# A change to a kernel

A Trainium2 kernel in Tile. Each change is traced through the code before it is run; then its result is given, and at the end why.

## The inputs

From the reference program:

~~~python
D_MODEL = 2048
BATCH = 1
SEQ = 256
DEPTH = 1
D_MIX = D_MODEL
D_LRU = D_MIX // 2
D_RET = D_MIX - D_LRU
LRU_BLOCKS = 8
LRU_BLOCK_W = D_LRU // LRU_BLOCKS
CONV_W = 4
LRU_C = 8.0
RET_HEADS = 8
RET_HD = D_RET // RET_HEADS
CHUNK = 128
ROPE_BASE = 10000.0
D_FF = ((8 * D_MODEL + 3 * 256 - 1) // (3 * 256)) * 256
EPS = 1e-6
SPLITS = (D_LRU, 2 * D_LRU, 2 * D_LRU + D_RET, 2 * D_LRU + 2 * D_RET, 2 * D_LRU + 3 * D_RET)
D_IN = 2 * D_LRU + 4 * D_RET
kernel_name = "hymba_rglru_retention_hybrid"
_drawn_inputs = setup_inputs
def setup_inputs(seed: int = 0) -> dict:
    key = jax.random.key(seed)
    ks = jax.random.split(key, 20)
    f32 = jnp.float32
    def nrm(k, shape, scale):
        return jax.random.normal(k, shape, f32) * scale
    u = jax.random.uniform(ks[8], (DEPTH, D_LRU), f32, 0.9, 0.999)
    s = u ** (1.0 / LRU_C)
    lru_lambda = jnp.log(s) - jnp.log1p(-s)
    return {
        "x": nrm(ks[0], (BATCH, SEQ, D_MODEL), 1.0),
        "ln1_w": 1.0 + nrm(ks[1], (DEPTH, D_MODEL), 0.02),
        "w_in": nrm(ks[2], (DEPTH, D_MODEL, D_IN), D_MODEL ** -0.5),
        "conv_w": nrm(ks[3], (DEPTH, CONV_W, D_LRU), CONV_W ** -0.5),
        "conv_b": nrm(ks[4], (DEPTH, D_LRU), 0.01),
        "gate_a_w": nrm(ks[5], (DEPTH, LRU_BLOCKS, LRU_BLOCK_W, LRU_BLOCK_W), LRU_BLOCK_W ** -0.5),
        "gate_a_b": nrm(ks[6], (DEPTH, D_LRU), 0.01),
        "gate_x_w": nrm(ks[7], (DEPTH, LRU_BLOCKS, LRU_BLOCK_W, LRU_BLOCK_W), LRU_BLOCK_W ** -0.5),
        "gate_x_b": nrm(ks[9], (DEPTH, D_LRU), 0.01),
        "lru_lambda": lru_lambda,
        "ret_gn_w": 1.0 + nrm(ks[10], (DEPTH, D_RET), 0.02),
        "w_out": nrm(ks[11], (DEPTH, D_MIX, D_MODEL), D_MIX ** -0.5),
        "ln2_w": 1.0 + nrm(ks[12], (DEPTH, D_MODEL), 0.02),
        "w_ffn_gate": nrm(ks[13], (DEPTH, D_MODEL, D_FF), D_MODEL ** -0.5),
        "w_ffn_up": nrm(ks[14], (DEPTH, D_MODEL, D_FF), D_MODEL ** -0.5),
        "w_ffn_down": nrm(ks[15], (DEPTH, D_FF, D_MODEL), D_FF ** -0.5),
        "final_norm_w": 1.0 + nrm(ks[16], (D_MODEL,), 0.02),
    }
def setup_inputs(seed=0):
    import zlib
    import numpy as np
    out = dict(_drawn_inputs(seed))
    spreads = {}
    factors = {'ln1_w': 2.929,
     'conv_b': 9.048,
     'gate_a_b': 64.0,
     'gate_x_b': 64.0,
     'ret_gn_w': 6.952,
     'ln2_w': 4.275,
     'final_norm_w': 8.456}
    for name, (base, spread) in spreads.items():
        noise = np.random.default_rng([zlib.crc32(name.encode()), seed]).standard_normal(out[name].shape)
        drawn = base * np.exp(spread * noise) if base else spread * noise
        out[name] = __import__('jax').numpy.asarray(drawn.astype(out[name].dtype))
    for name, factor in factors.items():
        out[name] = (out[name] * factor).astype(out[name].dtype)
    return out
~~~

## The kernel

This version passes the check below. Parts that the changes do not touch are left out, as marked.

~~~python
import math
from contextlib import ExitStack
import concourse.bass as bass
import concourse.tile as tile
from concourse import mybir
from concourse._compat import with_exitstack
F32 = mybir.dt.float32
F32R = mybir.dt.float32r
AF = mybir.ActivationFunctionType
ALU = mybir.AluOpType
PSUM = bass.MemoryType.PSUM
P = 128
D = 2048
S = 256
KT = D // P
DFF = 5632
FT = DFF // P
NLRU = 8
NH = 8
EPS = 1e-6
TINY = 1e-30
C_LN1, C_LN2, C_CW, C_CB, C_BA, C_BX, C_LAM, C_GN = 0, 16, 32, 64, 72, 80, 88, 96
N_SMALL = 104
SUMMED = 2
@with_exitstack
def tile_hymba_layer(ctx: ExitStack, tc: tile.TileContext, A: dict, out: bass.AP):
    nc = tc.nc
    v, act, pool, pe = nc.vector, nc.scalar, nc.gpsimd, nc.tensor
    cpool = ctx.enter_context(tc.tile_pool(name="consts", bufs=1))
    apool = ctx.enter_context(tc.tile_pool(name="acts", bufs=54))
    xpool = ctx.enter_context(tc.tile_pool(name="resid", bufs=10))
    rpool = ctx.enter_context(tc.tile_pool(name="raw", bufs=7))
    wpool = ctx.enter_context(tc.tile_pool(name="split", bufs=4))
    tpool = ctx.enter_context(tc.tile_pool(name="tmp", bufs=8))
    epool = ctx.enter_context(tc.tile_pool(name="conv", bufs=2))
    pmm = ctx.enter_context(tc.tile_pool(name="pmm", bufs=4, space=PSUM))
    paux = ctx.enter_context(tc.tile_pool(name="paux", bufs=4, space=PSUM))
    counter = [0]
    def nm(s):
        counter[0] += 1
        return f"{s}_{counter[0]}"
    def act_tile(name, dt=F32):
        return apool.tile([P, 512], dt, tag="act", name=nm(name))
    def tmp(name):
        return tpool.tile([P, S], F32, tag="tmp", name=nm(name))
    def bank(name):
        return pmm.tile([P, 512], F32, tag="mm", name=nm(name))
    def aux(name):
        return paux.tile([P, 512], F32, tag="aux", name=nm(name))
    xt = []
    for i in range(KT // 2):
        xt.append(xpool.tile([P, 512], F32, tag="xh", name=f"x_{i}"))
    small = cpool.tile([P, N_SMALL], F32, name="small")
    def xs(k):
        return xt[k // 2][:, (k % 2) * S : (k % 2) * S + S]
    ident = cpool.tile([P, P], F32, name="ident")
    ones = cpool.tile([P, P], F32, name="ones")
    eps_t = cpool.tile([P, 1], F32, name="eps_t")
    v.memset(ones, 1.0)
    v.memset(eps_t, EPS)
    warm = cpool.tile([P, 1], F32, name="warm")
    act.activation(out=warm, in_=eps_t, func=AF.Tanh)
    ps_warm = aux("warm")
    for _ in range(9):
        pe.matmul(ps_warm[:, :P], ones, ones, start=True, stop=True)
    def col(c):
        return small[:, c : c + 1]
    def split(dst_h, dst_l, src):
        act.copy(out=dst_h, in_=src)
        v.tensor_tensor(out=dst_l, in0=src, in1=dst_h.bitcast(F32), op=ALU.subtract)
    class Unit:
        def __init__(self, src, pieces=1, before=None, after=None):
            self.src, self.pieces, self.before, self.after = src, pieces, before, after
            self.h, self.l = [], []
        def load(self, j):
            raw = rpool.tile([P, 1024], F32, tag="raw", name=nm("raw"))
            h = wpool.tile([P, 1024], F32R, tag="wh", name=nm("wh"))
            l = wpool.tile([P, 1024], F32R, tag="wl", name=nm("wl"))
            n = 1024 // self.pieces
            for p in range(self.pieces):
                o = p * n
                nc.sync.dma_start(out=raw[:, o : o + n], in_=self.src[:, j * 1024 + o : j * 1024 + o + n])
                if self.before:
                    self.before(j * self.pieces + p)
            for p in range(self.pieces):
                o = p * n
                split(h[:, o : o + n], l[:, o : o + n], raw[:, o : o + n])
                if self.after:
                    self.after(j * self.pieces + p)
            self.h.append(h)
            self.l.append(l)
        def part(self, k, w, c0, cw):
            o = k * w + c0
            j, o = o // 1024, o % 1024
            return self.h[j][:, o : o + cw], self.l[j][:, o : o + cw]
    halfway = []
    program = []
    def mm_fm(ps, wh, wl, hl, first, last):
        pe.matmul(ps, wh, hl, start=first, stop=False)
        pe.matmul(ps[:, :S], wl, hl[:, :S], start=False, stop=last)
    def mm_fm1(ps, wh, wl, hl, first, last):
        pe.matmul(ps, wh, hl[:, :S], start=first, stop=False)
        pe.matmul(ps, wh, hl[:, S:], start=False, stop=False)
        pe.matmul(ps, wl, hl[:, :S], start=False, stop=last)
    def mm_tm(ps, hl, t, wh, wl, first, last):
        if isinstance(hl, tuple):
            h, l, o = hl
            ah, al = h[:, o + t * P : o + t * P + P], l[:, o + t * P : o + t * P + P]
        else:
            ah, al = hl[:, t * P : t * P + P], hl[:, S + t * P : S + t * P + P]
        pe.matmul(ps, ah, wh, start=first, stop=False)
        pe.matmul(ps, ah, wl, start=False, stop=False)
        pe.matmul(ps, al, wh, start=False, stop=last)
    def halves(ps, dst):
        act.copy(out=dst, in_=ps[:, S : 2 * S])
        v.tensor_tensor(out=dst, in0=ps[:, :S], in1=dst, op=ALU.add)
    def fm_tile(unit, acts, order, post, one=False, room=bank):
        def run():
            ps = room("fm")
            for n, k in enumerate(order):
                if n == 8 and halfway:
                    halfway.pop()()
                wh, wl = unit.part(k, P, 0, P)
                if one:
                    mm_fm1(ps[:, :S], wh, wl, acts[k], n == 0, n == len(order) - 1)
                else:
                    mm_fm(ps, wh, wl, acts[k], n == 0, n == len(order) - 1)
            post(ps)
        program.append(([unit], run))
    def tm_block(units, acts, post, together=1, split=()):
        pieces = [(0, 0, 512)] + [(1, c0, cw) for c0, cw in split or [(0, 512)]]
        ps = {}
        def mm(unit, i, k, piece):
            t, c0, cw = piece
            wh, wl = unit.part(k, 512, c0, cw)
            first, last = i == 0 and k == 0, i == len(units) - 1 and k == 3
            mm_tm(ps[piece][:, c0 : c0 + cw], acts(4 * i + k), t, wh, wl, first, last)
        def chunk(first, group):
            def run():
                if first == 0:
                    for piece in pieces:
                        ps[piece] = bank("tm")
                its = [(unit, first + n, k) for n, unit in enumerate(group) for k in range(4)]
                if first + len(group) < len(units):
                    for it in its:
                        for piece in pieces:
                            mm(*it, piece)
                    return
                for piece in pieces:
                    for it in its:
                        mm(*it, piece)
                    t, c0, cw = piece
                    post(t, ps[piece], c0, cw)
            return run
        n = len(units) - together
        for i in range(n):
            program.append(([units[i]], chunk(i, [units[i]])))
        program.append((units[n:], chunk(n, units[n:])))
    later = []
    def defer(steps, f):
        later.append([steps, f])
    def tick():
        due = []
        for e in later:
            e[0] -= 1
        due = [e for e in later if e[0] <= 0]
        for e in due:
            later.remove(e)
        for e in due:
            e[1]()
    def rsqrt_small(dst, var, scale, n):
        t0 = cpool.tile([P, n], F32, name=nm("rs0"))
        t1 = cpool.tile([P, n], F32, name=nm("rs1"))
        act.activation(out=t1, in_=var, func=AF.Sqrt, scale=scale, bias=eps_t)
        v.tensor_scalar(out=t0, in0=var, scalar1=scale, scalar2=EPS, op0=ALU.mult, op1=ALU.add)
        v.reciprocal(out=t1, in_=t1)
        v.tensor_tensor(out=t0, in0=t0, in1=t1, op=ALU.mult)
        v.tensor_tensor(out=t0, in0=t0, in1=t1, op=ALU.mult)
        v.tensor_scalar(out=t0, in0=t0, scalar1=-0.5, scalar2=1.5, op0=ALU.mult, op1=ALU.add)
        v.tensor_tensor(out=dst, in0=t0, in1=t1, op=ALU.mult)
    def rms_scale(sumsq, r_tok, r_bc, then=None):
        ps = aux("rms")
# ... lines 183 to 190 left out
        def spread():
            ps2 = aux("rmsb")
            pe.matmul(ps2[:, :S], ones, dg, start=True, stop=True)
            act.copy(out=r_bc, in_=ps2[:, :S])
            if then:
                then()
        halfway.append(spread)
    r1_tok = cpool.tile([P, 2], F32, name="r1_tok")
    r1 = cpool.tile([P, S], F32, name="r1")
    r2_tok = cpool.tile([P, 2], F32, name="r2_tok")
    sumsq = cpool.tile([P, 512], F32, name="sumsq")
# ... lines 202 to 219 left out
    c2 = cpool.tile([P, NLRU], F32, name="c2")
# ... lines 221 to 225 left out
    def pair(lst, n, name):
        if lst[n // 2] is None:
            lst[n // 2] = act_tile(name)
        return lst[n // 2][:, (n % 2) * S : (n % 2) * S + S]
    def load_gates():
        for i in range(4):
            raw = act_tile("gw")
            nc.sync.dma_start(out=raw, in_=A["gates"][i])
            gw[i] = (act_tile("gh", F32R), act_tile("gl", F32R))
            split(gw[i][0], gw[i][1], raw)
    def lru_decay():
        lam = small[:, C_LAM : C_LAM + NLRU]
        n8 = [P, NLRU]
        al, e, q, s, p = (cpool.tile(n8, F32, name=nm("lam")) for _ in range(5))
# ... lines 240 to 244 left out
        for _ in range(3):
# ... lines 246 to 257 left out
    def lru_in(n, ps):
        xe = epool.tile([P, 260], F32, tag="xe", name=nm("xe"))
        pool.memset(xe[:, 0:3], 0.0)
        v.tensor_tensor(out=xe[:, 3 : 3 + S], in0=ps[:, :S], in1=r1, op=ALU.mult)
        c = pair(xc, n, "xc")
        act.activation(out=c, in_=xe[:, 0:S], func=AF.Identity, scale=col(C_CW + n), bias=col(C_CB + n))
        for tap in range(1, 4):
            v.scalar_tensor_tensor(
                out=c, in0=xe[:, tap : tap + S], scalar=col(C_CW + 8 * tap + n), in1=c, op0=ALU.mult, op1=ALU.add
            )
        xcs[n] = act_tile("xcs", F32R)
        split(xcs[n][:, :S], xcs[n][:, S:], c)
    def lru_gate(n):
        c = pair(xc, n, "xc")
        ps = aux("gate")
# ... lines 273 to 283 left out
    def lru_roots():
        for i in range(4):
            root[i] = act_tile("root")
            act.activation(out=root[i], in_=tt[i], func=AF.Sqrt)
    def lru_scan(n):
        t, s = pair(tt, n, "tt"), pair(root, n, "root")
        p, a, b = tmp("p"), tmp("a"), tmp("b")
        v.scalar_tensor_tensor(out=p, in0=t, scalar=1.0, in1=s, op0=ALU.add, op1=ALU.mult)
        v.reciprocal(out=p, in_=p)
        v.scalar_tensor_tensor(out=a, in0=t, scalar=1.0, in1=s, op0=ALU.subtract, op1=ALU.mult)
        v.scalar_tensor_tensor(out=a, in0=a, scalar=-1.0, in1=p, op0=ALU.mult, op1=ALU.mult)
        act.activation(out=b, in_=s, func=AF.Square)
        v.tensor_tensor(out=b, in0=b, in1=t, op=ALU.add)
        v.tensor_tensor(out=b, in0=b, in1=p, op=ALU.mult)
        v.tensor_tensor(out=b, in0=b, in1=pair(iu, n, "iu"), op=ALU.mult)
        v.tensor_tensor_scan(out=pair(hs, n, "hs"), data0=a, data1=b, initial=0.0, op0=ALU.mult, op1=ALU.add)
    y = [None] * KT
    def lru_out(n, ps):
        g, q = tmp("g"), tmp("q")
        v.tensor_tensor(out=g, in0=ps[:, :S], in1=r1, op=ALU.mult)
        act.activation(out=q, in_=g, func=AF.Square, scale=math.sqrt(0.044715))
        v.scalar_tensor_tensor(out=q, in0=q, scalar=1.0, in1=g, op0=ALU.add, op1=ALU.mult)
        act.activation(out=q, in_=q, func=AF.Tanh, scale=math.sqrt(2.0 / math.pi))
        v.scalar_tensor_tensor(out=g, in0=q, scalar=1.0, in1=g, op0=ALU.add, op1=ALU.mult)
        v.scalar_tensor_tensor(out=g, in0=g, scalar=0.5, in1=pair(hs, n, "hs"), op0=ALU.mult, op1=ALU.mult)
        hl = act_tile("y", F32R)
        split(hl[:, :S], hl[:, S:], g)
        y[n] = hl
    trig = [None]
    cr = cpool.tile([P, S], F32, name="cr")
    sr = cpool.tile([P, S], F32, name="sr")
# ... lines 315 to 319 left out
    def load_ret():
        for h in range(NH):
            decay[h] = act_tile("decay")
            pool.dma_start(out=decay[h][:, :384], in_=A["decay"][h])
    def rope_tables():
        pool.tensor_tensor(out=cr, in0=trig[0][:, :S], in1=r1, op=ALU.mult)
        pool.tensor_tensor(out=sr, in0=trig[0][:, S:], in1=r1, op=ALU.mult)
    half = {}
# ... lines 328 to 330 left out
        half[(which, j, e)] = t
# ... lines 332 to 344 left out
    def v_out(c, t, ps):
        vv[2 * t + c] = act_tile("v")
        act.activation(out=vv[2 * t + c], in_=ps, func=AF.Copy, scale=r1_tok[:, t : t + 1])
    def rg_out(c, t, ps):
        g, s = act_tile("rg"), act_tile("sg")
        act.activation(out=g, in_=ps, func=AF.Copy, scale=r1_tok[:, t : t + 1])
        act.activation(out=s, in_=g, func=AF.Tanh, scale=0.5)
        v.scalar_tensor_tensor(out=s, in0=s, scalar=1.0, in1=g, op0=ALU.add, op1=ALU.mult)
        sg[2 * t + c] = s
    def head(h):
        cs = slice(S * (h % 2), S * (h % 2) + S)
        q, k = qk[("q", h // 2)][:, cs], qk[("k", h // 2)][:, cs]
        ps = aux("sc")
        pe.matmul(ps[:, 0:S], k[:, 0:P], q, start=True, stop=True)
        pe.matmul(ps[:, S : S + P], k[:, P:S], q[:, P:S], start=True, stop=True)
        sc = act_tile("sc")
        v.tensor_tensor(out=sc[:, :384], in0=ps[:, :384], in1=decay[h][:, :384], op=ALU.mult)
        def pv():
            c, o = h // 4, (h % 4) * P
            po = aux("pv")
            v0, v1 = vv[c][:, o : o + P], vv[2 + c][:, o : o + P]
            pe.matmul(po[:, 0:P], sc[:, 0:P], v0, start=True, stop=True)
            pe.matmul(po[:, P : 2 * P], sc[:, P : 2 * P], v0, start=True, stop=False)
            pe.matmul(po[:, P : 2 * P], sc[:, 2 * P : 3 * P], v1, start=False, stop=True)
            for t in range(2):
                if oo[2 * t + c] is None:
                    oo[2 * t + c] = act_tile("o")
                act.copy(out=oo[2 * t + c][:, o : o + P], in_=po[:, t * P : t * P + P])
        defer(1, pv)
    mv = cpool.tile([P, 16, 2], F32, name="mv")
    gr = cpool.tile([P, 16], F32, name="gr")
    gnh = cpool.tile([P, NH], F32, name="gnh")
    def group_norm():
        for t in range(2):
            for h in range(NH):
                o = oo[2 * t + h // 4][:, (h % 4) * P : (h % 4) * P + P]
                st = epool.tile([P, 6], F32, tag="st", name=nm("st"))
                v.bn_stats(out=st, in_=o)
                v.bn_aggr(out=mv[:, 8 * t + h, :], in_=st)
        rsqrt_small(gr, mv[:, :, 1], 1.0, 16)
        v.tensor_scalar(out=gnh, in0=small[:, C_GN : C_GN + NH], scalar1=0.5, scalar2=None, op0=ALU.mult)
    def group_norm_apply(i):
        t, c = i % 2, i // 2
        for h in range(4 * c, 4 * c + 4):
            o = oo[2 * t + c][:, (h % 4) * P : (h % 4) * P + P]
            n = 8 * t + h
            pool.tensor_scalar(
                out=o, in0=o, scalar1=mv[:, n, 0:1], scalar2=gr[:, n : n + 1], op0=ALU.subtract, op1=ALU.mult
            )
        o = oo[2 * t + c]
        pool.tensor_tensor(out=o, in0=o, in1=sg[2 * t + c], op=ALU.mult)
    def ret_y(h):
        ps = aux("yt")
        for t in range(2):
            o = oo[2 * t + h // 4][:, (h % 4) * P : (h % 4) * P + P]
            pe.transpose(ps[:, t * P : t * P + P], o, ident)
        hl = act_tile("y", F32R)
        g = gnh[:, h : h + 1]
        act.activation(out=hl[:, :S], in_=ps[:, :S], func=AF.Copy, scale=g)
        v.scalar_tensor_tensor(
            out=hl[:, S:], in0=ps[:, :S], scalar=g, in1=hl[:, :S].bitcast(F32), op0=ALU.mult, op1=ALU.subtract
        )
        y[NLRU + h] = hl
    hh = [None] * (KT // 2)
    hf = [None]
    class Left:
        names = ("a11", "a21", "a12", "a22", "s1", "s2", "s3", "s4")
        def __init__(self, f, sums):
            self.h, self.l = [act_tile("ah", F32R)], [act_tile("al", F32R)]
            split(self.h[0], self.l[0], f)
            if sums:
                a11, a21, a12, a22 = (f[:, n * P : n * P + P] for n in range(4))
                g = act_tile("s")
                s1, s2, s3, s4 = (g[:, n * P : n * P + P] for n in range(4))
                v.tensor_tensor(out=s1, in0=a22, in1=a21, op=ALU.subtract)
                v.tensor_tensor(out=s2, in0=a11, in1=s1, op=ALU.add)
                v.tensor_tensor(out=s3, in0=a11, in1=a21, op=ALU.subtract)
                v.tensor_tensor(out=s4, in0=a12, in1=s2, op=ALU.subtract)
                self.h.append(act_tile("sh", F32R))
                self.l.append(act_tile("sl", F32R))
                split(self.h[1], self.l[1], g)
        def __getitem__(self, which):
            n = self.names.index(which)
            o = n % 4 * P
            return self.h[n // 4][:, o : o + P], self.l[n // 4][:, o : o + P]
    def out_post(f, ps):
        x = xs(f)
        if f < KT - 2:
            t = act_tile("op")[:, :S]
            halves(ps, t)
            v.tensor_tensor(out=x, in0=x, in1=t, op=ALU.add)
        else:
            v.tensor_tensor(out=x, in0=ps[:, :S], in1=x, op=ALU.add)
        if f % 2 == 0:
            hf[0] = act_tile("hf")
        act.activation(out=hf[0][:, (f % 2) * S : (f % 2) * S + S], in_=x, func=AF.Copy, scale=col(C_LN2 + f))
        if f % 2:
            hh[f // 2] = Left(hf[0], f // 2 < SUMMED)
        sq = sumsq[:, :S] if f == 0 else act_tile("sq")[:, :S]
        act.activation(out=sq, in_=x, func=AF.Square)
        if f:
            v.tensor_tensor(out=sumsq[:, :S], in0=sumsq[:, :S], in1=sq, op=ALU.add)
    r2_half = cpool.tile([P, 2], F32, name="r2_half")
    r2_sq = cpool.tile([P, 2], F32, name="r2_sq")
    def norm2():
        ps = bank("rms")
        for t in range(2):
            pe.matmul(ps[:, 2 * t : 2 * t + 2], sumsq[:, t * P : t * P + P], ones[:, 0:2], start=True, stop=True)
        rsqrt_small(r2_tok, ps[:, 0:4:2], 1.0 / D, 2)
        v.tensor_scalar(out=r2_half, in0=r2_tok, scalar1=0.5, scalar2=None, op0=ALU.mult)
        v.tensor_tensor(out=r2_sq, in0=r2_half, in1=r2_tok, op=ALU.mult)
    htok = {}
    def resid_tok(cb):
        for t in range(2):
            ps = bank("ht")
            for i in range(4):
                pe.transpose(ps[:, i * P : i * P + P], xs(4 * cb + i)[:, t * P : t * P + P], ident)
            htok[(cb, t)] = xpool.tile([P, 512], F32, tag="xh", name=nm("htok"))
            act.copy(out=htok[(cb, t)], in_=ps)
    NB = DFF // 512
    ff = [None] * (FT // 2)
    ffh = [None] * (FT // 2)
    ffl = [None] * (FT // 2)
    class Quad:
        def __init__(self, j, i):
            self.src, self.sums = A["w_gu"][j * (KT // 2) + i], i < SUMMED
            self.parts = {}
        def cut(self, names, raw):
            h, l = (wpool.tile([P, 1024], F32R, tag=g, name=nm(g)) for g in ("wh", "wl"))
            split(h, l, raw)
            for n, name in enumerate(names):
                self.parts[name] = h[:, n * 512 : n * 512 + 512], l[:, n * 512 : n * 512 + 512]
        def load(self, half):
            r = rpool.tile([P, 1024], F32, tag="raw", name=nm("raw"))
            nc.sync.dma_start(out=r, in_=self.src[:, half * 1024 : half * 1024 + 1024])
            if not self.sums:
                self.cut(("b22", "b21") if half else ("b11", "b12"), r)
                return
            if half == 0:
                self.ra = r
                self.parts["b11"] = act_tile("bh", F32R), act_tile("bl", F32R)
                split(*self.parts["b11"], r[:, :512])
                return
            b11, b12, b22, b21 = self.ra[:, :512], self.ra[:, 512:], r[:, :512], r[:, 512:]
            ta, tb = (rpool.tile([P, 1024], F32, tag="raw", name=nm("sum")) for _ in range(2))
            t1, t2, t3, t4 = ta[:, :512], ta[:, 512:], tb[:, :512], tb[:, 512:]
            v.tensor_tensor(out=t1, in0=b11, in1=b12, op=ALU.add)
            v.tensor_tensor(out=t2, in0=t1, in1=b22, op=ALU.add)
            self.cut(("t1", "t2"), ta)
            v.tensor_tensor(out=t3, in0=b12, in1=b22, op=ALU.add)
            v.tensor_tensor(out=t4, in0=t2, in1=b21, op=ALU.add)
            self.cut(("t3", "t4"), tb)
            self.cut(("b22", "b21"), r)
    EIGHT = (
        ("c11", "a11", "b11"), ("c11", "a12", "b21"), ("c21", "a21", "b11"), ("c21", "a22", "b21"),
        ("c12", "a11", "b12"), ("c12", "a12", "b22"), ("c22", "a21", "b12"), ("c22", "a22", "b22"),
    )
    SEVEN = (
        ("p1", "a11", "b11"), ("p5", "s1", "t1"), ("p6", "s2", "t2"), ("p7", "s3", "t3"),
        ("c11", "a12", "b21"), ("c21", "a22", "t4"), ("c12", "s4", "b22"),
    )
    def ffn_block(j):
        quads = [Quad(j, i) for i in range(KT // 2)]
        todo = [(i, p) for i, q in enumerate(quads) for p in (SEVEN if q.sums else EIGHT)]
        firsts, lasts = {}, {}
        for n, (i, (c, _, _)) in enumerate(todo):
            firsts.setdefault(c, n)
            lasts[c] = n
        ps, at = {}, [0]
        post = ffn_post(j, ps)
        def step(i):
            def run():
                while at[0] < len(todo) and todo[at[0]][0] == i:
                    n, (c, a, b) = at[0], todo[at[0]][1]
                    if firsts[c] == n:
                        ps[c] = (bank if c[0] == "p" else aux)(c)
                    (ah, al), (bh, bl) = hh[i][a], quads[i].parts[b]
                    pe.matmul(ps[c], ah, bh, start=firsts[c] == n, stop=False)
                    pe.matmul(ps[c], ah, bl, start=False, stop=False)
                    pe.matmul(ps[c], al, bh, start=False, stop=lasts[c] == n)
                    if lasts[c] == n:
                        post(c)
                    at[0] += 1
                if j == 0 and i == SUMMED:
                    norm2()
                if j == 0 and i > 3:
                    resid_tok(i - 4)
            return run
        for i, q in enumerate(quads):
            program.append(([q], step(i)))
    def ffn_post(j, ps):
        part = {}
        def other(c, name, a, b, op=ALU.subtract):
            part[c] = act_tile(name)
            v.tensor_tensor(out=part[c], in0=a, in1=b, op=op)
        def gated(t):
            g, u, th = part["c21" if t else "c11"], part["c22" if t else "c12"], act_tile("th")
            act.activation(out=th, in_=g, func=AF.Tanh, scale=r2_half[:, t : t + 1])
            v.scalar_tensor_tensor(out=g, in0=th, scalar=1.0, in1=g, op0=ALU.add, op1=ALU.mult)
            v.scalar_tensor_tensor(out=g, in0=u, scalar=r2_sq[:, t : t + 1], in1=g, op0=ALU.mult, op1=ALU.mult)
        def turn(b):
            pt = bank("ft")
            for c in range(2):
                for t, g in enumerate((part["c11"], part["c21"])):
                    o = c * S + t * P
                    pe.transpose(pt[:, o : o + P], g[:, (2 * b + c) * P : (2 * b + c) * P + P], ident)
            ff[2 * j + b] = act_tile("ff")
            act.copy(out=ff[2 * j + b], in_=pt)
        def post(c):
            if c == "p1":
                part["c11"] = act_tile("c11")
                act.copy(out=part["c11"], in_=ps[c])
            elif c == "p7":
                n = act_tile("n")
                v.tensor_tensor(out=n, in0=ps["p6"], in1=part["c11"], op=ALU.subtract)
                other("c12", "c12", n, ps["p5"])
                other("c21", "c21", n, ps["p7"])
                other("c22", "c22", part["c21"], ps["p5"])
            elif c in ("c11", "c12", "c22"):
                v.tensor_tensor(out=part[c], in0=ps[c], in1=part[c], op=ALU.add)
            elif c == "c21":
                v.tensor_tensor(out=part[c], in0=ps[c], in1=part[c], op=ALU.subtract)
            if c == "c12":
                gated(0)
            if c == "c22":
                gated(1)
                defer(3, lambda: turn(0))
                defer(4, lambda: turn(1))
        return post
    def ff_split(p):
        ffh[p], ffl[p] = act_tile("ffh", F32R), act_tile("ffl", F32R)
        split(ffh[p], ffl[p], ff[p])
    fw = [None] * 4
    def load_fw():
        for c in range(4):
            fw[c] = act_tile("fw")
            nc.sync.dma_start(out=fw[c], in_=A["final_norm_w"][c * 512 : c * 512 + 512].partition_broadcast(P))
    ssq = cpool.tile([P, 2, 5], F32, name="ssq")
    pre = cpool.tile([P, 2], F32, name="pre")
    m3 = cpool.tile([P, 2], F32, name="m3")
    r3 = cpool.tile([P, 2], F32, name="r3")
    def down_post(cb, t, ps, c0, cw):
        h = htok[(cb, t)][:, c0 : c0 + cw]
        n = cb + (c0 > 0)
        v.tensor_tensor(out=h, in0=ps[:, c0 : c0 + cw], in1=h, op=ALU.add)
        j = act_tile("junk")
        act.activation(out=j[:, :cw], in_=h, func=AF.Square, accum_out=ssq[:, t, n : n + 1])
        if c0 + cw < 512 or cb < 3:
            pool.tensor_tensor(out=h, in0=h, in1=fw[cb][:, c0 : c0 + cw], op=ALU.mult)
            if (cb, t) == (2, 0):
                act.activation(out=warm, in_=ssq[:, t, n : n + 1], func=AF.Sqrt)
            if n == 2 + t:
                p = pre[:, t : t + 1]
                v.tensor_reduce(out=p, in_=ssq[:, t, : n + 1], axis=mybir.AxisListType.X, op=ALU.add)
                v.tensor_scalar(out=p, in0=p, scalar1=1.0 / D, scalar2=EPS, op0=ALU.mult, op1=ALU.add)
            return
        q, r, w = ssq[:, t, n : n + 1], r3[:, t : t + 1], m3[:, t : t + 1]
        act.activation(out=r, in_=q, func=AF.Sqrt, scale=1.0 / D, bias=pre[:, t : t + 1])
        v.tensor_scalar(out=w, in0=q, scalar1=1.0 / D, scalar2=pre[:, t : t + 1], op0=ALU.mult, op1=ALU.add)
        v.reciprocal(out=r, in_=r)
        v.tensor_scalar(out=w, in0=w, scalar1=-0.5, scalar2=r, op0=ALU.mult, op1=ALU.mult)
        v.tensor_scalar(out=w, in0=w, scalar1=r, scalar2=1.5, op0=ALU.mult, op1=ALU.add)
        v.tensor_scalar(out=r, in0=w, scalar1=r, scalar2=None, op0=ALU.mult)
        rows = out[t * P : t * P + P, :]
        for c in (0, 1, 3, 2):
            z = htok[(c, t)]
            if c == 3:
                v.scalar_tensor_tensor(
                    out=h, in0=h, scalar=r, in1=fw[cb][:, c0 : c0 + cw], op0=ALU.mult, op1=ALU.mult
                )
                if c0:
                    v.tensor_scalar(out=z[:, :c0], in0=z[:, :c0], scalar1=r, scalar2=None, op0=ALU.mult)
            elif c == 2 and t == 0:
                pool.tensor_scalar(out=z, in0=z, scalar1=r, scalar2=None, op0=ALU.mult)
            elif c == 1:
                act.activation(out=z, in_=z, func=AF.Copy, scale=r)
            else:
                v.tensor_scalar(out=z, in0=z, scalar1=r, scalar2=None, op0=ALU.mult)
            (act if c % 2 and t else nc.sync).dma_start(out=rows[:, c * 512 : c * 512 + 512], in_=z)
    def load_x(k):
        if k == 0:
            nc.sync.dma_start(out=small, in_=A["small"])
        if k < 2:
            nc.sync.dma_start(out=xt[0][:, k * S : k * S + S], in_=A["x"][0][:, k * S : k * S + S])
        elif k % 2 == 0:
            nc.sync.dma_start(out=xt[k // 2], in_=A["x"][k // 2])
    g0 = [
        Unit(A["w_lx0"][i], 2, lambda k, i=i: load_x(4 * i + k), lambda k, i=i: make_u(4 * i + k)) for i in range(4)
    ]
    g0_ps = []
    def group0(i):
        def run():
            if i == 0:
                for _ in range(4):
                    g0_ps.append(bank("g0"))
            for k in range(4):
                a = u[4 * i + k]
                for p in range(3):
                    for f in range(4):
                        wh, wl = g0[i].part(k, 512, f * P, P)
                        pe.matmul(
                            g0_ps[f][:, :S], (wh, wh, wl)[p], a[:, S:] if p == 1 else a[:, :S],
                            start=i == 0 and k == 0 and p == 0, stop=i == 3 and k == 3 and p == 2,
                        )
                if i == 3 and k == 2:
                    rms_scale(sumsq[:, :S], r1_tok, r1, then)
            if i == 1:
                nc.sync.dma_start(out=ident, in_=A["ident"])
            if i == 3:
                load_gates()
                trig[0] = act_tile("trig")
                nc.sync.dma_start(out=trig[0], in_=A["trig"])
        def then():
            for n in range(4):
                lru_in(n, g0_ps[n])
                defer(5 + n, lambda n=n: lru_gate(n))
            lru_decay()
        return run
    for i in range(4):
        program.append(([g0[i]], group0(i)))
    for n in range(4, NLRU):
        def post(ps, n=n):
            defer(1, lambda: lru_in(n, ps))
            defer(9, lambda: lru_gate(n))
            if n == NLRU - 1:
                defer(10, lru_roots)
                for m in range(NLRU):
                    defer((12, 15, 18, 20, 22, 24, 26, 28)[m], lambda m=m: lru_scan(m))
        fm_tile(Unit(A["w_lx1"][n - 4]), u, range(KT), post, one=True, room=aux if n < 6 else bank)
    first = [True]
    for which in ("k", "q"):
        for j in range(4):
            for e in range(2):
                def post(ps, which=which, j=j, e=e):
                    if first[0]:
                        rope_tables()
                        first[0] = False
                    if (which, j, e) == ("q", 1, 0):
                        load_ret()
                    qk_half(which, j, e, ps)
                fm_tile(Unit(A["w_" + which][2 * j + e]), u, range(KT), post)
    for c in range(2):
        tm_block([Unit(A["w_v"][4 * c + i]) for i in range(4)], lambda k: u[k], lambda t, ps, c0, cw, c=c: v_out(c, t, ps))
    for c in range(2):
        def post(t, ps, c0, cw, c=c):
            rg_out(c, t, ps)
            if t == 1 and c == 1:
                defer(2, group_norm)
                for i in range(4):
                    defer(2, lambda i=i: group_norm_apply(i))
                for h in range(NH):
                    defer(7 + h // 4, lambda h=h: ret_y(h))
        tm_block([Unit(A["w_rg"][4 * c + i]) for i in range(4)], lambda k: u[k], post)
    head_at = len(program) - 8
    for n in range(NLRU):
        fm_tile(Unit(A["w_lg"][n]), u, range(KT), lambda ps, n=n: lru_out(n, ps), one=True)
    order = list(range(6)) + list(range(NLRU, KT)) + [6, 7]
    for f in range(KT):
        fm_tile(Unit(A["w_out"][f]), y, order, lambda ps, f=f: out_post(f, ps), one=f >= KT - 2)
    for j in range(NB):
        ffn_block(j)
    for cb in range(4):
        if cb == 0:
            program.append(([], load_fw))
        units = [
            Unit(A["w_down"][11 * cb + i], 1, (lambda k, i=i: ff_split(2 * i + k)) if cb == 0 else None)
            for i in range(11)
        ]
        tm_block(
            units, lambda k: (ffh[k // 2], ffl[k // 2], (k % 2) * S),
            lambda t, ps, c0, cw, cb=cb: down_post(cb, t, ps, c0, cw),
            together=2 if cb == 3 else 1, split=[(0, 256), (256, 256)] if cb == 3 else (),
        )
    AHEAD = 3
    loads = [(un, j) for units, _ in program for un in units for j in range(2)]
    done, need = 0, 0
    for step, (units, run) in enumerate(program):
        need += 2 * len(units)
        while done < min(len(loads), need + AHEAD):
            un, j = loads[done]
            un.load(j)
            done += 1
        if head_at <= step < head_at + NH:
            head(step - head_at)
        run()
        tick()
    while later:
        tick()
def _fm(w, np):
    k, n = w.shape
    return w.reshape(k // P, P, n // P, P).transpose(2, 1, 0, 3).reshape(n // P, P, k)
def _tm(w, np):
    k, n = w.shape
    a = w.reshape(k // 512, 4, P, n // 512, 512).transpose(3, 0, 2, 1, 4)
    return a.reshape(n // 512 * (k // 512), P, 2048)
def _quads(left, right, np):
    k, n = left.shape
    a, b = (w.reshape(k // 256, 2, P, n // 512, 512).transpose(3, 0, 1, 2, 4) for w in (left, right))
    q = np.stack([a[:, :, 0], b[:, :, 0], b[:, :, 1], a[:, :, 1]], axis=3)
    return q.reshape(n // 512 * (k // 256), P, 2048)
def _rope_order(np):
    idx = []
    for j in range(NH // 2):
        for e in range(2):
            for h in (2 * j, 2 * j + 1):
                idx.extend(range(h * P + 64 * e, h * P + 64 * e + 64))
    return np.array(idx)
def kernel(**inputs):
    import numpy as np
    import concourse.bacc as bacc
    from concourse.bass_utils import run_bass_kernel_spmd
# ... lines 756 to 760 left out
    def cols(a):
        return a.reshape(-1, P).T
    arrays = {
        "x": g["x"][0].T.reshape(KT // 2, 2, P, S).transpose(0, 2, 1, 3).reshape(KT // 2, P, 512),
        "small": np.concatenate(
            [
                cols(g["ln1_w"][0]), cols(g["ln2_w"][0]), cols(g["conv_w"][0].reshape(-1)), cols(g["conv_b"][0]),
                cols(g["gate_a_b"][0]), cols(g["gate_x_b"][0]), cols(g["lru_lambda"][0]), cols(g["ret_gn_w"][0]),
            ],
            axis=1,
        ),
        "gates": np.stack([g["gate_a_w"][0], g["gate_x_w"][0]], axis=1)
        .reshape(4, 2, 2, P, P).transpose(0, 3, 1, 2, 4).reshape(4, P, 512),
        "w_lx0": _tm(seg[0][:, :512], np),
        "w_lx1": _fm(seg[0][:, 512:], np),
        "w_lg": _fm(seg[1], np),
        "w_q": _fm(seg[2][:, rope], np),
        "w_k": _fm(seg[3][:, rope], np),
        "w_v": _tm(seg[4], np),
        "w_rg": _tm(seg[5], np),
        "w_out": _fm(g["w_out"][0], np),
        "w_gu": _quads(g["w_ffn_gate"][0], g["w_ffn_up"][0], np),
        "w_down": _tm(g["w_ffn_down"][0], np),
        "final_norm_w": g["final_norm_w"],
    }
    pos = np.arange(S, dtype=f32)
    inv = (f32(10000.0) ** (-np.arange(0, P, 2, dtype=f32) / f32(P))).astype(f32)
    ang = (pos[:, None] * inv[None, :]).astype(f32)
    trig = np.concatenate([np.cos(ang).T, np.sin(ang).T], axis=1).astype(f32)
    arrays["trig"] = np.concatenate([trig, trig], axis=0)
    lg = np.log1p(-np.exp2(-5.0 - np.arange(NH, dtype=np.float64)))
    i, j = np.arange(S)[None, :], np.arange(P)[:, None]
    dec = np.where(i >= j, np.exp(lg[:, None, None] * np.maximum(i - j, 0)), 0.0) * P**-0.5
    arrays["decay"] = np.concatenate([dec, dec[:, :, :P]], axis=2).astype(f32)
    arrays["ident"] = np.eye(P, dtype=f32)
    nc = bacc.Bacc("TRN2", target_bir_lowering=False, num_devices=1)
    feed, aps = {}, {}
    for name, a in arrays.items():
        a = np.ascontiguousarray(a)
        feed[f"in_{name}"] = a
        aps[name] = nc.dram_tensor(f"in_{name}", a.shape, mybir.dt.from_np(a.dtype), kind="ExternalInput").ap()
    out = nc.dram_tensor("out", (S, D), F32, kind="ExternalOutput").ap()
    with tile.TileContext(nc, schedule_with_timeline_sim=True) as tc:
        tile_hymba_layer(tc, aps, out)
    r = run_bass_kernel_spmd(nc, [feed], core_ids=[0])
    return r.results[0]["out"].reshape(1, S, D)
~~~

## The check

Each version is built for the chip and then run in the instruction-level simulator with its race detector on. The run must end, and the outputs must be finite and agree with the reference within bounds. A version can fail by a data race, a semaphore race, a deadlock, NaN or inf, wrong values, a read of memory that it has not written, or a refusal by the build. The simulator fills memory that was never written with NaN and refuses most reads of bytes that still belong to an earlier tile. Tile gives a tile its slot at its first write; tiles of one tag take their slots in the order in which the code first writes them, while other ready work may be reordered; a deadlock over slots is found when the kernel is built.

## Change 1, to the kernel above

~~~diff
--- before.py
+++ after.py
@@ -22,17 +22,20 @@
 C_LN1, C_LN2, C_CW, C_CB, C_BA, C_BX, C_LAM, C_GN = 0, 16, 32, 64, 72, 80, 88, 96
 N_SMALL = 104
 SUMMED = 2
+SUMMED_DOWN = 2
 @with_exitstack
 def tile_hymba_layer(ctx: ExitStack, tc: tile.TileContext, A: dict, out: bass.AP):
     nc = tc.nc
     v, act, pool, pe = nc.vector, nc.scalar, nc.gpsimd, nc.tensor
     cpool = ctx.enter_context(tc.tile_pool(name="consts", bufs=1))
-    apool = ctx.enter_context(tc.tile_pool(name="acts", bufs=54))
+    apool = ctx.enter_context(tc.tile_pool(name="acts", bufs=58))
     xpool = ctx.enter_context(tc.tile_pool(name="resid", bufs=10))
-    rpool = ctx.enter_context(tc.tile_pool(name="raw", bufs=7))
+    rpool = ctx.enter_context(tc.tile_pool(name="raw", bufs=5))
     wpool = ctx.enter_context(tc.tile_pool(name="split", bufs=4))
-    tpool = ctx.enter_context(tc.tile_pool(name="tmp", bufs=8))
-    epool = ctx.enter_context(tc.tile_pool(name="conv", bufs=2))
+    early = ctx.enter_context(ExitStack())
+    epool = early.enter_context(tc.tile_pool(name="conv", bufs=2))
+    tpool = early.enter_context(tc.tile_pool(name="tmp", bufs=8))
+    late = []
     pmm = ctx.enter_context(tc.tile_pool(name="pmm", bufs=4, space=PSUM))
     paux = ctx.enter_context(tc.tile_pool(name="paux", bufs=4, space=PSUM))
     counter = [0]
@@ -41,6 +44,8 @@
         return f"{s}_{counter[0]}"
     def act_tile(name, dt=F32):
         return apool.tile([P, 512], dt, tag="act", name=nm(name))
+    def late_tile(name, dt=F32):
+        return late[0].tile([P, 512], dt, tag="late", name=nm(name))
     def tmp(name):
         return tpool.tile([P, S], F32, tag="tmp", name=nm(name))
     def bank(name):
@@ -463,11 +468,9 @@
             act.copy(out=htok[(cb, t)], in_=ps)
     NB = DFF // 512
     ff = [None] * (FT // 2)
-    ffh = [None] * (FT // 2)
-    ffl = [None] * (FT // 2)
     class Quad:
-        def __init__(self, j, i):
-            self.src, self.sums = A["w_gu"][j * (KT // 2) + i], i < SUMMED
+        def __init__(self, src, sums, before=None):
+            self.src, self.sums, self.before = src, sums, before
             self.parts = {}
         def cut(self, names, raw):
             h, l = (wpool.tile([P, 1024], F32R, tag=g, name=nm(g)) for g in ("wh", "wl"))
@@ -477,6 +480,8 @@
         def load(self, half):
             r = rpool.tile([P, 1024], F32, tag="raw", name=nm("raw"))
             nc.sync.dma_start(out=r, in_=self.src[:, half * 1024 : half * 1024 + 1024])
+            if half == 0 and self.before:
+                self.before()
             if not self.sums:
                 self.cut(("b22", "b21") if half else ("b11", "b12"), r)
                 return
@@ -503,35 +508,47 @@
         ("p1", "a11", "b11"), ("p5", "s1", "t1"), ("p6", "s2", "t2"), ("p7", "s3", "t3"),
         ("c11", "a12", "b21"), ("c21", "a22", "t4"), ("c12", "s4", "b22"),
     )
-    def ffn_block(j):
-        quads = [Quad(j, i) for i in range(KT // 2)]
-        todo = [(i, p) for i, q in enumerate(quads) for p in (SEVEN if q.sums else EIGHT)]
+    def block(quads, lefts, post, ps, tail=(), after=None):
+        n = len(quads) - (2 if tail else 0)
+        todo = [(i, c, a, b, 0, 512) for i, q in enumerate(quads[:n]) for c, a, b in (SEVEN if q.sums else EIGHT)]
+        for c, c0, cw in tail:
+            todo += [(n, c, a, b, c0, cw, i) for i in range(n, len(quads)) for o, a, b in EIGHT if o == c[:3]]
         firsts, lasts = {}, {}
-        for n, (i, (c, _, _)) in enumerate(todo):
-            firsts.setdefault(c, n)
-            lasts[c] = n
-        ps, at = {}, [0]
-        post = ffn_post(j, ps)
+        for m, (_, c, *_) in enumerate(todo):
+            firsts.setdefault(c, m)
+            lasts[c] = m
+        at = [0]
         def step(i):
             def run():
                 while at[0] < len(todo) and todo[at[0]][0] == i:
-                    n, (c, a, b) = at[0], todo[at[0]][1]
-                    if firsts[c] == n:
-                        ps[c] = (bank if c[0] == "p" else aux)(c)
-                    (ah, al), (bh, bl) = hh[i][a], quads[i].parts[b]
-                    pe.matmul(ps[c], ah, bh, start=firsts[c] == n, stop=False)
-                    pe.matmul(ps[c], ah, bl, start=False, stop=False)
-                    pe.matmul(ps[c], al, bh, start=False, stop=lasts[c] == n)
-                    if lasts[c] == n:
+                    m, (_, c, a, b, c0, cw, *q) = at[0], todo[at[0]]
+                    if firsts[c] == m:
+                        ps[c] = (aux if c in ("c11", "c12", "c21", "c22") else bank)(c)
+                    q = q[0] if q else i
+                    (ah, al), (bh, bl) = lefts[q][a], (t[:, c0 : c0 + cw] for t in quads[q].parts[b])
+                    p, last = ps[c][:, c0 : c0 + cw], lasts[c] == m
+                    pe.matmul(p, ah, bh, start=firsts[c] == m, stop=False)
+                    pe.matmul(p, ah, bl, start=False, stop=False)
+                    pe.matmul(p, al, bh, start=False, stop=last)
+                    if last:
                         post(c)
                     at[0] += 1
-                if j == 0 and i == SUMMED:
-                    norm2()
-                if j == 0 and i > 3:
-                    resid_tok(i - 4)
+                if after:
+                    after(i)
             return run
-        for i, q in enumerate(quads):
-            program.append(([q], step(i)))
+        for i in range(n):
+            program.append(([quads[i]], step(i)))
+        if tail:
+            program.append((quads[n:], step(n)))
+    def ffn_block(j):
+        def after(i):
+            if j == 0 and i == SUMMED:
+                norm2()
+            if j == 0 and i > 3:
+                resid_tok(i - 4)
+        ps = {}
+        quads = [Quad(A["w_gu"][j * (KT // 2) + i], i < SUMMED) for i in range(KT // 2)]
+        block(quads, hh, ffn_post(j, ps), ps, after=after)
     def ffn_post(j, ps):
         part = {}
         def other(c, name, a, b, op=ALU.subtract):
@@ -568,25 +585,70 @@
                 gated(0)
             if c == "c22":
                 gated(1)
-                defer(3, lambda: turn(0))
-                defer(4, lambda: turn(1))
+                wait = SUMMED_DOWN if j == NB - 1 else SUMMED
+                defer(wait + 1, lambda: turn(0))
+                defer(wait + 2, lambda: turn(1))
         return post
-    def ff_split(p):
-        ffh[p], ffl[p] = act_tile("ffh", F32R), act_tile("ffl", F32R)
-        split(ffh[p], ffl[p], ff[p])
     fw = [None] * 4
     def load_fw():
         for c in range(4):
-            fw[c] = act_tile("fw")
+            fw[c] = late_tile("fw")
             nc.sync.dma_start(out=fw[c], in_=A["final_norm_w"][c * 512 : c * 512 + 512].partition_broadcast(P))
     ssq = cpool.tile([P, 2, 5], F32, name="ssq")
     pre = cpool.tile([P, 2], F32, name="pre")
     m3 = cpool.tile([P, 2], F32, name="m3")
     r3 = cpool.tile([P, 2], F32, name="r3")
-    def down_post(cb, t, ps, c0, cw):
+    dl = [None] * (FT // 2)
+    def down_block(d):
+        ps = {}
+        def make(p):
+            dl[p] = Left(ff[p], p < SUMMED_DOWN)
+        def tile_of(c):
+            return 2 * d + int(c[2]) - 1, int(c[1]) - 1
+        def into(c, a, b=None, op=ALU.add):
+            h = htok[tile_of(c)]
+            t = a
+            if b is not None:
+                t = act_tile("part")
+                v.tensor_tensor(out=t, in0=a, in1=b, op=ALU.subtract)
+            v.tensor_tensor(out=h, in0=h, in1=t, op=op)
+            return t
+        def post(c):
+            if c == "p1":
+                ps["a1"] = act_tile("part")
+                act.copy(out=ps["a1"], in_=ps[c])
+                into("c11", ps["a1"])
+            elif c == "p7":
+                n = act_tile("n")
+                v.tensor_tensor(out=n, in0=ps["p6"], in1=ps["a1"], op=ALU.subtract)
+                into("c12", n, ps["p5"])
+                m = into("c21", n, ps["p7"], ALU.subtract)
+                into("c22", m, ps["p5"])
+            elif c[0] == "c":
+                cb, t = tile_of(c)
+                if d and c == "c22":
+                    h = htok[cb, t]
+                    v.tensor_tensor(out=h[:, :S], in0=ps[c][:, :S], in1=h[:, :S], op=ALU.add)
+                    down_post(cb, t, 0, S)
+                    v.tensor_tensor(out=h[:, S:], in0=ps[c][:, S:], in1=h[:, S:], op=ALU.add)
+                elif c == "c22b":
+                    h = htok[cb, t][:, S:]
+                    v.tensor_tensor(out=h, in0=ps[c][:, S:], in1=h, op=ALU.add)
+                    down_post(cb, t, S, S)
+                else:
+                    h = htok[cb, t]
+                    v.tensor_tensor(out=h, in0=ps[c], in1=h, op=ALU.add)
+                    down_post(cb, t, 0, 512)
+        n = FT // 2
+        quads = [
+            Quad(A["w_down"][d * n + i], i < SUMMED_DOWN, (lambda i=i: make(i)) if d == 0 else None) for i in range(n)
+        ]
+        tail = [("c11", 0, 512), ("c12", 0, 512), ("c21", 0, 512)]
+        tail += [("c22", 0, S), ("c22b", S, S)] if d else [("c22", 0, 512)]
+        block(quads, dl, post, ps, tail)
+    def down_post(cb, t, c0, cw):
         h = htok[(cb, t)][:, c0 : c0 + cw]
         n = cb + (c0 > 0)
-        v.tensor_tensor(out=h, in0=ps[:, c0 : c0 + cw], in1=h, op=ALU.add)
         j = act_tile("junk")
         act.activation(out=j[:, :cw], in_=h, func=AF.Square, accum_out=ssq[:, t, n : n + 1])
         if c0 + cw < 512 or cb < 3:
@@ -701,20 +763,16 @@
     order = list(range(6)) + list(range(NLRU, KT)) + [6, 7]
     for f in range(KT):
         fm_tile(Unit(A["w_out"][f]), y, order, lambda ps, f=f: out_post(f, ps), one=f >= KT - 2)
+    def swap():
+        early.close()
+        late.append(ctx.enter_context(tc.tile_pool(name="late", bufs=5)))
+    program.append(([], swap))
     for j in range(NB):
         ffn_block(j)
-    for cb in range(4):
-        if cb == 0:
+        if j == 0:
             program.append(([], load_fw))
-        units = [
-            Unit(A["w_down"][11 * cb + i], 1, (lambda k, i=i: ff_split(2 * i + k)) if cb == 0 else None)
-            for i in range(11)
-        ]
-        tm_block(
-            units, lambda k: (ffh[k // 2], ffl[k // 2], (k % 2) * S),
-            lambda t, ps, c0, cw, cb=cb: down_post(cb, t, ps, c0, cw),
-            together=2 if cb == 3 else 1, split=[(0, 256), (256, 256)] if cb == 3 else (),
-        )
+    for d in range(2):
+        down_block(d)
     AHEAD = 3
     loads = [(un, j) for units, _ in program for un in units for j in range(2)]
     done, need = 0, 0
@@ -737,6 +795,10 @@
     k, n = w.shape
     a = w.reshape(k // 512, 4, P, n // 512, 512).transpose(3, 0, 2, 1, 4)
     return a.reshape(n // 512 * (k // 512), P, 2048)
+def _sides(w):
+    k, n = w.shape
+    a = w.reshape(k, n // 1024, 2, 512)
+    return (a[:, :, e].reshape(k, n // 2) for e in range(2))
 def _quads(left, right, np):
     k, n = left.shape
     a, b = (w.reshape(k // 256, 2, P, n // 512, 512).transpose(3, 0, 1, 2, 4) for w in (left, right))
@@ -780,7 +842,7 @@
         "w_rg": _tm(seg[5], np),
         "w_out": _fm(g["w_out"][0], np),
         "w_gu": _quads(g["w_ffn_gate"][0], g["w_ffn_up"][0], np),
-        "w_down": _tm(g["w_ffn_down"][0], np),
+        "w_down": _quads(*_sides(g["w_ffn_down"][0]), np),
         "final_norm_w": g["final_norm_w"],
     }
     pos = np.arange(S, dtype=f32)
~~~

### Trace

**Step 1. Hunks in order.**
- `SUMMED_DOWN = 2` is new. `acts` goes 54 to 58 and `raw` 7 to 5. `conv` and `tmp` move into an `early` stack, and `late` is an empty list.
- `late_tile` is new, with tag "late".
- `ffh`, `ffl` and `ff_split` go. `Quad` takes a source and a `before` callback.
- `ffn_block` becomes `block` with an optional tail and `after`. PSUM rooms: the four `c..` names use aux, everything else uses bank.
- The `turn` defers become `wait + 1` and `wait + 2`. `fw` moves to the late pool.
- `down_block` replaces the four `tm_block` calls. `down_post` loses its PSUM add.
- `swap` and `load_fw` are program steps. `load_fw` now follows FFN block 0.
- `_sides` is new, and `w_down` is laid out as quads.

**Step 2. Space.** `acts` grows by 4 × 2048 = 8192 bytes and `raw` shrinks by 2 × 4096 = 8192, which cancels. `late` needs 5 × 2048 = 10240. The closed pools held 8 × 1024 = 8192 for `tmp`, 2 × 1056 = 2112 for `xe`, and 2 × 32 = 64 for the two padded `st` slots, 10368 in all. The late pool fits in what they leave.

**Step 3. Does anything use `tmp` or `conv` after `swap`?** Program steps are: group0 0-3, lx1 4-7, k and q 8-23, v 24-31, rg 32-39, lg 40-47, w_out 48-63, swap 64. The last `lru_scan` is deferred 28 from step 7, so it runs at step 34. `group_norm` is deferred 2 from 39. `lru_out` ends at 47. Among printed lines nothing uses them later, and `late[0]` exists before `load_fw` at step 73. `lru_gate` and `qk_half` are partly left out; their scheduled steps are also far before 64.

**Step 4. Weight layout.** `_sides` gives even and odd 512-column groups, each (5632, 1024). `_quads` then yields 2 × 22 = 44 rows of [P, 2048], and the index `d * n + i` with n = 22 spans 0..43. Left is output block 2d and right is 2d + 1. `tile_of("c12")` gives (2d + 1, 0) and `tile_of("c21")` gives (2d, 1). `turn` places c0t0, c0t1, c1t0, c1t1, which are a11, a21, a12, a22 as `Left` slices them. The mapping agrees.

**Step 5. Seven-product algebra.** With n = p6 − p1, the contributions are c12: n − p5; c21: −(n − p7); c22: (n − p7) − p5; c11: p1. `into("c21", n, ps["p7"], ALU.subtract)` computes h − t and returns t = n − p7, which `into("c22", m, ps["p5"])` uses. The signs match `ffn_post`. Each Vector instruction has at most one PSUM tensor input, as the Trainium skill's PSUM page requires.

**Step 6. The split tail for d = 1.** `c22` accumulates 512 columns for quads 2..19, then columns 0..255 for quads 20 and 21. `c22b` takes columns 256..511 of those two in another bank with its own start. The post adds `ps[c][:, S:]` of `c22` and later that of `c22b`, so nothing is lost. Columns 256..511 of `c22` never get a stop of their own; the skill's PSUM page says `last_mm` has no observable effect on hardware. For t = 1, n is 3 then 4, and `pre` reduces `ssq[:, 1, :4]` at n = 3, after cb 2. For t = 0, `pre` comes at cb 2. These are whole.

**Step 7. Slots of "act" and "wh" in the down part.** `dl` ends at 2 × 4 + 20 × 2 = 48 tiles. With 4 for the `b11` pairs and 5 for parts the sum is 57 of 58. The tail holds 2 × 2 = 4 "wh" tiles of 4. The next quad's first cut waits only for PE work whose operands and banks already exist. A summed quad holds 4 "raw" tiles of 5. None of these stalls closes a loop.

**Step 8. When does `turn` run?** `turn` takes `bank("ft")`, and pmm has 4 slots. A block takes all four at its step 0, since SEVEN first writes p1, p5, p6 and p7 with quad 0. Their last matmuls and posts come at step 1. `turn(0)` therefore must not fall between step 0 and step 1.

- Block 0, step 7: post("c22") runs `defer(3, turn(0))`, and that step's tick leaves 2.
- A middle seam, say block 4 to 5: step 0 leaves 1, step 1 leaves 0, so `turn(0)` is traced after the four banks' posts. That seam is sound.
- Block 10 to down: `wait` is 2, the same timing, sound too.
- Block 0 to 1: `program.append(([], load_fw))` puts a step between them, and the driver calls `tick()` after every step. `load_fw` leaves 1, and block 1's step 0 leaves 0. `turn(0)` is traced after step 0 and before step 1.

**Step 9. Can the early `turn(0)` still get a bank?** At that point p1, p5, p6 and p7 of block 1 occupy all 4 "mm" slots. The fifth tile, `ft`, is first written by `pe.transpose(pt...)` and needs one released. Step 1's matmuls into p1 are not first writes, so they might be moved ahead of the blocked transposes. That alone would let p1 finish.

Releasing p1 needs its reader: `act.copy(out=part["c11"], in_=ps[c])`. Its output is a fresh `act_tile("c11")`, first written in step 1. `turn(0)` was traced earlier and contains `ff[2 * j + b] = act_tile("ff")` with `act.copy(out=ff[2 * j + b], in_=pt)`. Both tiles carry tag "act", whose first writes keep code order. So `c11` cannot be written before `ff[0]`.

The other banks offer no way out. p6's reader writes the new tile `n`. p5's and p7's readers write the new tiles `c12`, `c21` and `c22`. All are "act" tiles behind `ff[0]`.

The loop is: `ff[0]` needs the transposes in `ft`; `ft` needs a bank among p1, p5, p6, p7; that bank's release needs a first write of a later "act" tile; that write must follow `ff[0]`. Free "act" slots do not help, since the order is what binds.

**Step 10. Is another "mm" slot free?** Block 0's p tiles were read in its step 1. `norm2` and `resid_tok` banks are read at once and released, but that only yields the four slots block 1 uses. There are no others, since `pmm` has `bufs=4`.

**Step 11. Weighing.** The algebra, layout, split tail and pool swap hold on the printed lines. The inserted `load_fw` step uses up one tick of the two `turn` defers and closes a slot cycle at the seam between FFN blocks 0 and 1. It rests on slot counts and tag order, not on timing, so every schedule should meet it. The forecast is a deadlock over slots, found at the build. A lesser doubt is closing SBUF pools while later PSUM pools stay open, where the Trainium skill does not say.

Verdict before the run: it deadlocks (chance of passing: 5 in 100).

### Result

The version deadlocked.

~~~text
DeadlockException: Deadlock detected!
Tile ft_909_4823 (needed by I-4824, InstMatmult from kernel.py::567) is waiting for a slot of tag 'mm' of pool 'pmm' (bufs=4); all of that tag's slots are held by p1_902_4795, p5_903_4799, p6_904_4803, p7_905_4807.
Tile c11_985_5165 (needed by I-5166, InstMatmult from kernel.py::530) is waiting for a slot of tag 'aux' of pool 'paux' (bufs=4); all of that tag's slots are held by c11_906_4811, c12_908_4819, c21_907_4815, c22_930_4910.
Tile wh_974_5135 (needed by I-5137, InstTensorCopy from kernel.py::74) is waiting for a slot of tag 'wh' of pool 'split' (bufs=4); all of that tag's slots are held by wh_958_5067, wh_960_5073, wh_962_5077, wh_972_5129.
Tile raw_988_5177 (needed by I-5178, InstDMACopy from kernel.py::482) is waiting for a slot of tag 'raw' of pool 'raw' (bufs=5); all of that tag's slots are held by raw_952_5031, raw_964_5081, raw_969_5123, raw_978_5143, sum_971_5126.
If the tiles on a line above must be live at the same time, raise bufs= for their tag or give some of them another tag.
  line 865, in kernel: with tile.TileContext(nc, schedule_with_timeline_sim=True) as tc:
~~~

## Trying a fix

Steps 8 and 9 found this fault. `ft_909` is the early `turn(0)` bank, and its holders `p1_902`, `p5_903`, `p6_904` and `p7_905` belong to block 1. The `load_fw` program step must go; calling `load_fw` inside `swap` loads the weights without another tick at a seam.

~~~diff
--- before.py
+++ after.py
@@ -767,9 +767,8 @@
         early.close()
         late.append(ctx.enter_context(tc.tile_pool(name="late", bufs=5)))
+        load_fw()
     program.append(([], swap))
     for j in range(NB):
         ffn_block(j)
-        if j == 0:
-            program.append(([], load_fw))
     for d in range(2):
         down_block(d)
~~~

With FFN steps adjacent, `turn(0)` of block 0 follows block 1's step 1, whose posts free the p banks. The four `fw` tiles fit the five late slots, and their earlier load waits only for finished `tmp` and `conv` tiles. At the down seam the defers have the same timing. The remaining risk is a fault hidden until now: 57 of 58 act slots, 5 raw slots around summed quads, or the numerical bounds. The counts favour a pass. Chance of passing: 84 in 100.

The patched version passed the check.

The pass confirms that the tag 'mm' cycle is gone and that no fault hidden behind it fails the check; the patched version was not run on a chip. The patch cures the fault at its source and keeps the change whole. It gives up only the later place of the `fw` loads, which now precede FFN block 0. Calling `load_fw()` inside `after` of an FFN block would also add no program step.

## Why change 1 failed

The deciding rule comes from the check's text: tiles of one tag are first written in the order in which the code writes them, and a slot is given only at that first write. Free "act" slots therefore cannot let the later readers of the four banks go first. Before the change, `load_fw` followed the last FFN block, where it crossed the two `turn` defers as well, but `tm_block` takes only two banks there and leaves two of the four 'mm' slots for `turn`.

On a chip. The build stops while the instructions are being ordered, so no program exists and nothing reaches a chip.

The trace in hindsight. The trace's forecast was right. Step 8 decided it by counting ticks across `load_fw`, and step 9 closed the loop through `ff[0]`. The message confirms the four holders. `c22_930` holding a slot while `ft_909` waits bears out step 9's allowance that later matmuls move ahead, since `c22` is first opened in step 2. The "act" link and the exact seam, block 0 to 1, rest on the code, not on a printed line. The lesser doubt about closing pools is settled for the check by the patched version, which passed with the pool swap kept. Step 3 partly rested on left-out lines.

To carry over. When a change inserts a program step, even an empty one, recount every deferral that crosses it. Where a deferred helper asks for a bank while open accumulation groups hold all slots of that tag, check that one of them can be released without a first write that must follow one of the helper's own.
